# A change to a kernel

A Trainium2 kernel in Tile for eight cores. Each change is traced through the code before it is run; then its result is given, and at the end why.

## The inputs

From the reference program:

~~~python
D_MODEL = 1024
BATCH = 1
SEQ = 1024
DEPTH = 1
CHUNK = 64
HEAD_DIM = 64
SB_HEADS = 8
SB_WIDTH = SB_HEADS * HEAD_DIM
SW_Q_HEADS = 8
SW_KV_HEADS = 2
SW_GROUP = SW_Q_HEADS // SW_KV_HEADS
SW_WIDTH = SW_Q_HEADS * HEAD_DIM
SW_KV_WIDTH = SW_KV_HEADS * HEAD_DIM
WINDOW = 128
WINDOW_CHUNKS = WINDOW // CHUNK
Q_BLOCK = 128
N_BRANCH = 2
IN_WIDTH = 3 * SB_WIDTH + SW_WIDTH + 2 * SW_KV_WIDTH + N_BRANCH * D_MODEL
IN_SPLITS = (SB_WIDTH, 2 * SB_WIDTH, 3 * SB_WIDTH,
             3 * SB_WIDTH + SW_WIDTH,
             3 * SB_WIDTH + SW_WIDTH + SW_KV_WIDTH,
             3 * SB_WIDTH + SW_WIDTH + 2 * SW_KV_WIDTH,
             3 * SB_WIDTH + SW_WIDTH + 2 * SW_KV_WIDTH + D_MODEL)
PEER_HEADS = 8
PEER_NKEYS = 128
PEER_EXPERTS = PEER_NKEYS * PEER_NKEYS
PEER_QDIM = 256
PEER_HALF = PEER_QDIM // 2
PEER_TOPK = 16
PEER_BLOCK = 128
RMS_EPS = 1e-6
kernel_name = 'hybrid_sb_swa_peer_adaln_block'
_drawn_inputs = setup_float32
def setup_float32(seed: int = 0) -> dict:
    key = jax.random.key(0)
    ks = jax.random.split(key, 16)
    f32 = jnp.float32
    d = D_MODEL
    return {
        'x': jax.random.normal(ks[0], (BATCH, SEQ, d), f32),
        'c': jax.random.normal(ks[1], (BATCH, d), f32),
        'w_ada': jax.random.normal(ks[2], (DEPTH, d, 6 * d), f32) * d ** -0.5,
        'b_ada': jax.random.normal(ks[3], (DEPTH, 6 * d), f32) * 0.01,
        'norm1_g': 1.0 + 0.02 * jax.random.normal(ks[4], (DEPTH, d), f32),
        'w_in': jax.random.normal(ks[5], (DEPTH, d, IN_WIDTH), f32) * d ** -0.5,
        'sb_proj': jax.random.normal(ks[6], (DEPTH, SB_WIDTH, d), f32) * SB_WIDTH ** -0.5,
        'sw_proj': jax.random.normal(ks[7], (DEPTH, SW_WIDTH, d), f32) * SW_WIDTH ** -0.5,
        'sw_sinks': jax.random.normal(ks[8], (DEPTH, SW_Q_HEADS), f32),
        'w_out': jax.random.normal(ks[9], (DEPTH, d, d), f32) * d ** -0.5,
        'norm2_g': 1.0 + 0.02 * jax.random.normal(ks[10], (DEPTH, d), f32),
        'peer_wq': jax.random.normal(ks[11], (DEPTH, d, PEER_HEADS * PEER_QDIM), f32) * d ** -0.5,
        'peer_sub_keys': jax.random.normal(ks[12], (DEPTH, PEER_HEADS, 2, PEER_NKEYS, PEER_HALF), f32) * PEER_HALF ** -0.5,
        'peer_u': jax.random.normal(ks[13], (DEPTH, PEER_EXPERTS, d), f32) * d ** -0.5,
        'peer_v': jax.random.normal(ks[14], (DEPTH, PEER_EXPERTS, d), f32) * PEER_HEADS ** -0.5,
        'final_g': 1.0 + 0.02 * jax.random.normal(ks[15], (d,), f32),
    }
def setup_float32(seed=0):
    import zlib
    import numpy as np
    out = dict(_drawn_inputs(seed))
    spreads = {}
    factors = {'b_ada': 3.125,
     'norm1_g': 3.929,
     'sw_sinks': 187.392,
     'norm2_g': 10.487,
     'final_g': 22.541}
    for name, (base, spread) in spreads.items():
        noise = np.random.default_rng([zlib.crc32(name.encode()), seed]).standard_normal(out[name].shape)
        drawn = base * np.exp(spread * noise) if base else spread * noise
        out[name] = jnp.asarray(drawn.astype(out[name].dtype))
    for name, factor in factors.items():
        out[name] = (out[name] * factor).astype(out[name].dtype)
    return out
def setup_inputs():
    return {k: jnp.asarray(v).astype(jnp.bfloat16) for k, v in setup_float32(0).items()}
~~~

## The kernel

This version passes the check below.

~~~python
from concourse import mybir
import concourse.bass as bass
BF = mybir.dt.bfloat16
H = mybir.dt.float16
F = mybir.dt.float32
FR = mybir.dt.float32r
I32 = mybir.dt.int32
A = mybir.ActivationFunctionType
O = mybir.AluOpType
X = mybir.AxisListType.X
GROUPS = [list(range(8))]
NEG = -1.0e6
KB = 1024
CORES = ("core_a", "core_b", "hbm")
def input_shard_spec():
    return {
        "w_ada": (None, None, CORES),
        "b_ada": (None, CORES),
        "peer_u": (None, CORES, None),
        "peer_v": (None, CORES, None),
        "sw_sinks": (None, CORES),
    }
def kernel(tc, ins, outs):
    with tc.sbuf_pool(name="sb", bufs=1) as P, tc.psum_pool(name="ps", bufs=1) as PS:
        body(tc, ins, outs, P, PS)
def body(tc, ins, outs, P, PS, dbg=None, stop=None):
    nc = tc.nc
    v, s, g, pe = nc.vector, nc.scalar, nc.gpsimd, nc.tensor
    uid = [0]
    def T(shape, dt, kb, name):
        uid[0] += 1
        return P.tile(shape, dt, name=f"{name}_{uid[0]}", tag=f"{name}_{uid[0]}", offset=int(kb * KB))
    def PA(name, dt=F):
        return PS.tile([128, 1024], dt, name=name, tag="A", bufs=2)
    def PB(name, dt=F):
        return PS.tile([128, 512 if dt == F else 1024], dt, name=name, tag="B", bufs=2)
    def P1(name, tag, dt=F):
        return PS.tile([128, 512 if dt == F else 1024], dt, name=name, tag=tag, bufs=1)
    def exchange(out, in_, **kw):
        with tc.collective(replica_groups=GROUPS, shared_outs=[out], sems=1) as cc:
            (r,) = cc.sems
            inc = cc.remote_dma_broadcast_einops(out, in_, remote_sem=r, **kw)
            cc.wait_inc(r, inc, acquire=[out])
    ident = T([128, 128], BF, 168, "ident")
    identh = T([128, 128], H, 168.25, "identh")
    identf = T([128, 128], F, 168.5, "identf")
    sbmask = T([128, 128], BF, 169, "sbmask")
    swbias = T([128, 256], BF, 169.25, "swbias")
    iota_b = T([128, 128], BF, 169.75, "iota_b")
    modT = T([128, 8, 6], F, 170, "modT")
    smallv = T([128, 128], F, 170.25, "smallv")
    fg_b = T([128, 1024], BF, 170.75, "fg_b")
    g1_b = T([128, 1024], F, 172.75, "g1_b")
    E8 = T([8, 8, 128], FR, 176.75, "E8")
    x1 = T([128, 1024], F, 184.75, "x1")
    xown = T([128, 1024], BF, 188.75, "xown")
    nidx = T([128, 128], I32, 190.75, "nidx")
    payl = T([128, 50], I32, 191.25, "payl")
    gvec = T([128, 2, 8], F, 191.5, "gvec")
    pid = nc.sync.partition_id()
    kvh = pid // 4
    cvec = T([128, 8], BF, 166, "cvec")
    bada = T([1, 768], BF, 0, "bada")
    gb16 = T([8, 2, 128], BF, 1.5, "gb16")
    sink1 = T([128, 1], BF, 167.75, "sink1")
    wada = T([128, 8, 768], BF, 96, "wada")
    wb = T([128, 8, 640], BF, 128, "wb")
    nc.sync.dma_start(out=cvec[:], in_=ins["c"][0].rearrange("(p k) -> p k", k=8))
    nc.sync.dma_start(out=bada[:], in_=ins["b_ada"][:, :])
    wv = ins["w_ada"][0].rearrange("(p k) n -> p k n", k=8)
    for q in range(2):
        nc.sync.dma_start(out=wada[:, 4 * q:4 * q + 4, :], in_=wv[:, 4 * q:4 * q + 4, :])
    nc.sync.dma_start(out=gb16[:, 0, :], in_=ins["norm1_g"][0].rearrange("(k p) -> k p", p=128))
    nc.sync.dma_start(out=gb16[:, 1, :], in_=ins["norm2_g"][0].rearrange("(k p) -> k p", p=128))
    nc.sync.dma_start(out=sink1[:], in_=ins["sw_sinks"][0:1, 0:1].to_broadcast([128, 1]))
    wi = ins["w_in"][0].rearrange("(k p) n -> p k n", p=128)
    for hf in range(2):
        nc.sync.dma_start(out=xown[hf * 64:hf * 64 + 64, :], in_=ins["x"][0, bass.ds(pid * 64 + hf * 512, 64), :])
    cols = ((0, 64, pid * 64 + 1536), (64, 64, pid * 64), (128, 64, kvh * 64 + 2048), (192, 64, pid * 64 + 512),
            (256, 64, pid * 64 + 1024), (320, 64, kvh * 64 + 2176), (384, 128, pid * 128 + 2304), (512, 128, pid * 128 + 3328))
    for c0, n, src in cols[:4]:
        nc.sync.dma_start(out=wb[:, :, c0:c0 + n], in_=wi[:, :, bass.ds(src, n)])
    onesf = T([128, 128], F, 4, "onesf")
    zc = T([128, 128], F, 4.5, "zc")
    mf = T([128, 128], F, 5, "mf")
    iot = T([128, 128], F, 5.5, "iot")
    d0 = T([128, 256], F, 6, "d0")
    d1 = T([128, 256], F, 7, "d1")
    slopes = T([128, 8], F, 2.25, "slopes")
    slope = T([128, 1], F, 2.5, "slope")
    nhalf = smallv[:, 112:113]
    g.memset(nhalf, -0.5)
    g.memset(onesf[:], 1.0)
    g.affine_select(identf[:], onesf[:], pattern=[[-1, 128]], compare_op=O.is_equal, fill=0.0, base=0, channel_multiplier=1)
    v.tensor_copy(ident[:], identf[:])
    v.tensor_copy(identh[:], identf[:])
    g.memset(zc[:], 0.0)
    g.affine_select(mf[:], zc[:], pattern=[[-1, 128]], compare_op=O.is_gt, fill=NEG, base=0, channel_multiplier=1)
    v.tensor_copy(sbmask[:], mf[:])
    g.iota(iot[:], pattern=[[1, 128]], base=0, channel_multiplier=0, allow_small_or_imprecise_dtypes=True)
    v.tensor_copy(iota_b[:], iot[:])
    v.tensor_copy(E8[:], identf[0:8, 0:8].unsqueeze(2).to_broadcast([8, 8, 128]))
    for h in range(8):
        g.memset(slopes[:, h:h + 1], -8.0 * 2.0 ** (-(h + 1)))
    nc.sync.dma_start(out=slope[:], in_=slopes[:, bass.ds(pid, 1)])
    g.iota(nidx[:], pattern=[[1, 128]], base=0, channel_multiplier=0)
    off = 0
    for a in range(8):
        n = 16 // (a + 1)
        g.iota(payl[:, off:off + n], pattern=[[1, n]], base=16 * a, channel_multiplier=0)
        off += n
    g.iota(payl[:, 42:50], pattern=[[16, 8]], base=128, channel_multiplier=0)
    with tc.high_priority(offset=-300):
        g.iota(d0[:], pattern=[[-1, 256]], base=128, channel_multiplier=1, allow_small_or_imprecise_dtypes=True)
        v.tensor_scalar(d1[:], d0[:], -1.0, None, op0=O.mult)
        v.tensor_tensor(d0[:], d0[:], d1[:], O.max)
        v.tensor_scalar(d0[:], d0[:], slope[:, 0:1], None, op0=O.mult)
        v.memset(d0[0:64, 0:64], NEG)
        v.memset(d0[0:64, 192:256], NEG)
        v.memset(d0[64:128, 0:128], NEG)
        v.tensor_copy(swbias[:], d0[:])
    csf = T([128, 8], F, 166.25, "csf")
    csh = T([128, 8], H, 166.5, "csh")
    one1 = T([1, 1], H, 166.75, "one1")
    mymod = T([128, 6], F, 167, "mymod")
    s.activation(csf[:], cvec[:], A.Silu)
    v.tensor_copy(csh[:], csf[:])
    v.memset(one1[:], 1.0)
    ps_m = PB("ps_m")
    for j in range(6):
        for k in range(8):
            pe.matmul(ps_m[:, j:j + 1], wada[:, k, j * 128:(j + 1) * 128], csh[:, k:k + 1], start=(k == 0), stop=False)
        pe.matmul(ps_m[:, j:j + 1], bada[0:1, j * 128:(j + 1) * 128], one1[:], start=False, stop=True)
    v.tensor_copy(mymod[:], ps_m[:, 0:6])
    exchange(modT[:], mymod[:], repeat="R p j -> S p R j")
    mod = modT[:].rearrange("p r j -> p (r j)")
    ps_g = PB("ps_g", BF)
    for i in range(2):
        pe.transpose(ps_g[:, i * 8:i * 8 + 8], gb16[0:8, i, :], ident[0:8, 0:8])
    v.tensor_copy(gvec[:].rearrange("p a k -> p (a k)"), ps_g[:, 0:16])
    a1, a2 = smallv[:, 32:40], smallv[:, 40:48]
    v.scalar_tensor_tensor(a1, mod[:, 8:16], 1.0, gvec[:, 0, :], O.add, O.mult)
    v.scalar_tensor_tensor(a2, mod[:, 32:40], 1.0, gvec[:, 1, :], O.add, O.mult)
    ssc = smallv[:, 0:2]
    xn1 = T([128, 1024], H, 8, "xn1")
    hown = [T([128, 4, 128], H, 80 + n, "hown") for n in range(2)]
    hT = [T([128, 8, 4, 128], H, 112 + 8 * n, "hT") for n in range(2)]
    s.activation(xn1[:], xown[:], A.Square, scale=1.0 / 32.0, accum_out=ssc[:, 0:1])
    v.tensor_scalar(ssc[:, 1:2], ssc[:, 0:1], 1e-6, None, op0=O.add)
    g.tensor_tensor(ssc[:, 1:2], ssc[:, 1:2], nhalf, O.pow)
    v.tensor_scalar(xn1[:], xown[:], ssc[:, 1:2], None, op0=O.mult)
    pxs = [P1("pxa", "C", H), P1("pxb", "D", H)]
    for n in range(2):
        for k in range(4):
            b = n * 4 + k
            pe.transpose(pxs[k % 2][:, b * 128:(b + 1) * 128], xn1[:, b * 128:(b + 1) * 128], identh[:])
    for n in range(2):
        for k in range(4):
            b = n * 4 + k
            src = pxs[k % 2][:, b * 128:(b + 1) * 128]
            if k % 2 == 0:
                v.tensor_scalar(hown[n][:, k, :], src, a1[:, b:b + 1], mod[:, b:b + 1], op0=O.mult, op1=O.add)
            else:
                s.activation(hown[n][:, k, :], src, A.Identity, bias=mod[:, b:b + 1], scale=a1[:, b:b + 1])
    with tc.collective(replica_groups=GROUPS, shared_outs=[hT[0][:], hT[1][:]], sems=2) as cc:
        incs = [cc.remote_dma_broadcast_einops(hT[n][:], hown[n][:], remote_sem=cc.sems[n], repeat="R p k t -> S p R k t") for n in range(2)]
        for n in range(2):
            cc.wait_inc(cc.sems[n], incs[n], acquire=[hT[n][:]])
    E = mybir.EngineType
    ordered = dict(engines={E.PE, E.DVE, E.Activation, E.Pool})
    with tc.manual_schedule(engines={E.SP}):
        v.tensor_copy(wb[0:1, 0, 256:257], hown[1][0:1, 0, 0:1])
        for c0, n, src in cols[4:]:
            nc.sync.dma_start(out=wb[:, :, c0:c0 + n], in_=wi[:, :, bass.ds(src, n)])
        urs = []
        uv = ins["peer_u"][0].rearrange("(a p) d -> p a d", p=128)
        def uload(q):
            ur = T([128, 4, 1024], BF, (64, 72, 56, 64)[q], "ur")
            if q < 3:
                g.tensor_copy(ur[0:1, 0, 0:1], hT[1][0:1, 0, 0, 0:1])
            nc.sync.dma_start(out=ur[:], in_=uv[:, 4 * q:4 * q + 4, :])
            urs.append(ur)
        uload(0)
        projs = [T([128, 4, 1024], BF, 138, "projs"), T([128, 4, 1024], BF, 176.75, "projs")]
        wo = T([128, 8, 1024], BF, 96, "wo")
        g.tensor_copy(projs[0][0:1, 0, 0:1], hT[1][0:1, 0, 0, 0:1])
        g.tensor_copy(wo[0:1, 0, 0:1], hT[1][0:1, 0, 0, 0:1])
        uload(1)
        for i, n in enumerate(("sb_proj", "sw_proj")):
            nc.sync.dma_start(out=projs[i][:], in_=ins[n][0].rearrange("(q p) n -> p q n", p=128))
        nc.sync.dma_start(out=wo[:], in_=ins["w_out"][0].rearrange("(k p) n -> p k n", p=128))
        uload(2)
        nc.sync.dma_start(out=fg_b[:], in_=ins["final_g"][:].unsqueeze(0).to_broadcast([128, 1024]))
    row8 = T([8, 128], FR, 167.5, "row8")
    ps_t2 = PB("ps_t2")
    pe.transpose(ps_t2[0:8, 0:128], mod[:, 16:24], identf[:])
    v.tensor_copy(row8[:], ps_t2[0:8, 0:128])
    for n in range(2):
        ps_g1 = PB("ps_g1")
        for a in range(4):
            pe.matmul(ps_g1[:, a * 128:(a + 1) * 128], E8[:, 4 * n + a, :], row8[:], start=True, stop=True)
        s.mul(g1_b[:, n * 512:(n + 1) * 512], ps_g1[:], 0.5)
    qT = T([128, 1024], FR, 148, "qT")
    kT = [T([128, 1024], FR, 184.75, "kT"), T([128, 1024], FR, 152, "kT")]
    v.memset(kT[0][64:128, :].bitcast(F), 0.0)
    v.memset(kT[1][0:64, :].bitcast(F), 0.0)
    warm = smallv[:, 26:27]
    with tc.manual_schedule(**ordered):
        pps = {}
        for n in (0, 1):
            pp = PA("pp")
            for i in (1, 0):
                pps[i, n] = pp[:, i * 512:(i + 1) * 512]
        for m in range(2):
            for n in (0, 1):
                for i in (1, 0):
                    for k in range(4):
                        pe.matmul(pps[i, n].rearrange("p (a t) -> p a t", a=8), wb[:, 4 * m + k, i * 128:(i + 1) * 128],
                                  hT[m][:, :, k, 64 * n:64 * n + 64], start=(m == 0 and k == 0), stop=(m == 1 and k == 3))
        s.activation(warm, nhalf, A.Softplus)
        for n in (0, 1):
            ns = slice(n * 512, (n + 1) * 512)
            v.tensor_copy(kT[1][64:128, ns], pps[1, n][64:128])
            v.tensor_copy(kT[0][0:64, ns], pps[1, n][0:64])
            s.copy(qT[:, ns], pps[0, n])
    def zmm(j, tag="A"):
        z = PA("z") if tag == "A" else PB("z")
        W = 128 * (j + 1)
        for n in range((W + 511) // 512):
            c0, c1 = n * 512, min(W, n * 512 + 512)
            pe.matmul(z[:, c0:c1], qT[:, j * 128:(j + 1) * 128], kT[1][:, c0:c1], start=True, stop=True, skip_group_check=True)
            if c1 == W:
                pe.matmul(z[:, W - 128:W], ident[:], sbmask[:], start=False, stop=True, skip_group_check=True)
        return z, W
    sinkc = smallv[:, 48:49]
    v.tensor_copy(sinkc, sink1[:])
    mx, nm, den, es = smallv[:, 56:64], smallv[:, 64:72], smallv[:, 72:80], smallv[:, 80:88]
    pw = T([128, 8, 256], H, 0, "pw")
    pT = T([128, 8, 256], H, 4, "pT")
    vt = T([128, 8, 128], H, 156, "vt")
    gss = [T([128, 8, 2, 64], H, 158 + 2 * n, "gs") for n in range(2)]
    grs = [T([128, 8, 2, 64], H, 162 + 2 * n, "gr") for n in range(2)]
    UTs = [T([128, 12, 8, 128], BF, 32, "UT"), T([128, 4, 8, 128], BF, 56, "UT")]
    def UT(e):
        return UTs[e // 12][:, e % 12]
    Ls, zs, ats, scs = {}, {}, {}, {}
    def first(j):
        off = 8 * KB + 512 * sum(range(j + 2, 9))
        z, W = zmm(j)
        Ls[j] = T([128, W], F, off / KB, "L")
        s.activation(Ls[j][:], z[:, 0:W], A.Softplus, scale=0.125)
    def scan(j):
        L = Ls[j]
        v.tensor_tensor_scan(L[:, ::-1], L[:, ::-1], L[:, ::-1], 0.0, O.add, O.max)
    def second(j):
        zs[j] = zmm(j, "A" if j > 3 else "B")
    def wsub(j):
        z, W = zs[j]
        L = Ls[j]
        v.scalar_tensor_tensor(L[:], z[:, 0:W], 0.125, L[:], O.mult, O.subtract)
    def expw(j):
        ats[j] = T([128, 128 * (j + 1)], H, (28.25, 27.75, 27, 26, 26.25, 24.75, 23, 21)[j], "at")
        s.activation(ats[j][:], Ls[j][:], A.Exp)
    pvs = {}
    def values(hf):
        pv = PA("pv")[:, 0:512]
        for m in range(2):
            for k in range(4):
                pe.matmul(pv.rearrange("p (a t) -> p a t", a=8), wb[:, 4 * m + k, 256:384], hT[m][:, :, k, 64 * hf:64 * hf + 64], start=(m == 0 and k == 0), stop=(m == 1 and k == 3))
        vT = T([128, 512], H, 95, "vT")
        s.copy(vT[:], pv)
        return vT
    def vturn(hf, vT):
        pv = PB("pv2", H)
        for a in range(4):
            pe.transpose(pv[:, a * 128:(a + 1) * 128], vT[:, a * 128:(a + 1) * 128], identh[:])
        v.tensor_copy(vt[:, 4 * hf:4 * hf + 4, :].rearrange("p a d -> p (a d)"), pv[:, 0:512])
    def window(q):
        scw = P1("scw", "DC"[q % 2])
        sv = scw[:].rearrange("p (a n) -> p a n", n=256)
        scs[q] = sv
        for b in range(2):
            a = 2 * q + b
            qb = qT[:, a * 128:(a + 1) * 128]
            if a == 0:
                pe.matmul(sv[:, b, 0:128], qb, kT[0][:, 0:128], start=True, stop=True, skip_group_check=True)
                pe.matmul(sv[:, b, 128:256], qb, kT[0][:, 0:128], start=False, stop=True, skip_group_check=True)
            else:
                pe.matmul(sv[:, b, :], qb, kT[0][:, (a - 1) * 128:(a + 1) * 128], start=(b == 0), stop=True, skip_group_check=True)
            pe.matmul(sv[:, b, :], ident[:], swbias[:], start=False, stop=True, skip_group_check=True)
    def wmax(q):
        sv = scs[q]
        if q == 0:
            v.memset(sv[:, 0, 0:128], 8 * NEG)
        hs = slice(2 * q, 2 * q + 2)
        v.tensor_reduce(mx[:, hs], sv[:, :, :], X, O.max)
        v.tensor_scalar(mx[:, hs], mx[:, hs], 0.125, sinkc, op0=O.mult, op1=O.max)
        v.tensor_scalar(nm[:, hs], mx[:, hs], -1.0, None, op0=O.mult)
    def wes(n):
        hs = (slice(0, 4), slice(6, 8), slice(4, 6))[n]
        s.activation(es[:, hs], nm[:, hs], A.Exp, bias=sinkc, scale=1.0)
    def wexp(q):
        for b in range(2):
            a = 2 * q + b
            s.activation(pw[:, a, :], scs[q][:, b, :], A.Exp, bias=nm[:, a:a + 1], scale=0.125, accum_out=den[:, a:a + 1])
    def wnorm(hf):
        hs = slice(hf * 4, hf * 4 + 4)
        v.tensor_tensor(den[:, hs], den[:, hs], es[:, hs], O.add)
        v.reciprocal(den[:, hs], den[:, hs])
        for a in range(hf * 4, hf * 4 + 4):
            (g if hf else v).tensor_scalar(pw[:, a, :], pw[:, a, :], den[:, a:a + 1], None, op0=O.mult)
    def wturn(hf):
        pt2 = PB("pt2", H)
        for b in range(8):
            pe.transpose(pt2[:, b * 128:(b + 1) * 128], pw[:, hf * 4 + b // 2, (b % 2) * 128:(b % 2 + 1) * 128], identh[:])
        v.tensor_copy(pT[:, hf * 4:hf * 4 + 4, :].rearrange("p a n -> p (a n)"), pt2[:])
    def turn(j):
        W = 128 * (j + 1)
        pt = PB("pt", H)
        for i in range(j + 1):
            pe.transpose(pt[:, i * 128:(i + 1) * 128], ats[j][:, i * 128:(i + 1) * 128], identh[:])
        atT = T([128, W], H, (30.75, 30.25, 29.5, 28.5, 9.5, 8, 29.5, 27.5)[j], "atT")
        (v.tensor_copy if j < 4 or j in (6, 4) else s.copy)(atT[:, 0:W], pt[:, 0:W])
        return atT
    def outs_sb(j, atT, py):
        for i in range(j + 1):
            pe.matmul(py[0:64, (j % 4) * 128:(j % 4 + 1) * 128], vt[:, i, 0:64], atT[:, i * 128:(i + 1) * 128], start=(i == 0), stop=(i == j))
    def outs_sw(hf, py):
        for a in range(hf * 4, hf * 4 + 4):
            o = py[64:128, (a % 4) * 128:(a % 4 + 1) * 128]
            if a > 0:
                pe.matmul(o, vt[:, a - 1, 64:128], pT[:, a, 0:128], start=True, stop=False)
            pe.matmul(o, vt[:, a, 64:128], pT[:, a, 128:256], start=(a == 0), stop=True)
    def gates(i):
        n, j = i // 2, i % 2
        pv = PA("pvg")[:, 0:512]
        for m in range(2):
            for k in range(4):
                pe.matmul(pv.rearrange("p (a t) -> p a t", a=8), wb[:, 4 * m + k, 384 + 128 * j:512 + 128 * j],
                          hT[m][:, :, k, 64 * n:64 * n + 64], start=(m == 0 and k == 0), stop=(m == 1 and k == 3))
        return pv
    def gates2(i, pv):
        n, j = i // 2, i % 2
        s.activation(gss[n][:, :, j, :], pv.rearrange("p (a t) -> p a t", a=8), A.Tanh, scale=0.5)
    def uturn(i, tag="C", eng=None):
        pu = PB("pu", BF) if tag == "B" else P1("pu", tag, BF)
        for k in range(8):
            pe.transpose(pu[:, k * 128:(k + 1) * 128], urs[i // 4][:, i % 4, k * 128:(k + 1) * 128], ident[:])
        dst = UT(i).rearrange("p k e -> p (k e)")
        if (eng or ("v" if i % 5 in (0, 2, 4) else "s")) == "v":
            v.tensor_copy(dst, pu[:])
        else:
            s.copy(dst, pu[:])
    wqs = [T([128, 8, 1024], BF, 64, "wq"), T([128, 8, 1024], BF, 96, "wq")]
    wqv = ins["peer_wq"][0].rearrange("(k p) n -> p k n", p=128)
    h2h = T([128, 2, 8, 64], H, 146, "h2h")
    evs = [T([128, 8, 8, 64], H, 80, "every"), T([128, 8, 8, 64], H, 128, "every")]
    gS = [T([128, 16, 512], H, 112, "gS"), T([128, 16, 512], H, 80, "gS")]
    ss2 = smallv[:, 88:92]
    def ysend(hf, py):
        yT = T([128, 512], H, 95, "yT")
        s.copy(yT[:], py[:])
        ybuf = T([128, 8, 64], H, 166, "ybuf")
        with tc.collective(replica_groups=GROUPS, shared_outs=[ybuf[:], grs[hf][:]], sems=2) as cc:
            i0 = cc.remote_dma_broadcast_einops(ybuf[:], yT[:].rearrange("p (a t) -> p a t", t=64), remote_sem=cc.sems[0], rearrange="R p S t -> S p R t")
            i1 = cc.remote_dma_broadcast_einops(grs[hf][:], gss[hf][:], remote_sem=cc.sems[1], rearrange="R p S j t -> S p R j t")
            cc.wait_inc(cc.sems[0], i0, acquire=[ybuf[:]])
            cc.wait_inc(cc.sems[1], i1, acquire=[grs[hf][:]])
        return ybuf
    def merge(hf, ybuf):
        ys = T([128, 2, 4, 64], H, 167, "ys")
        for i in range(2):
            yv = ybuf[64 * i:64 * i + 64].rearrange("p (q b) t -> p b q t", b=2)
            v.tensor_copy(ys[0:64, i], yv[:, 0])
            v.tensor_copy(ys[64:128, i], yv[:, 1])
        psm = PA("psm")
        for i in range(2):
            for r in range(8):
                for q in range(4):
                    pe.matmul(psm[:, i * 512 + r * 64:i * 512 + r * 64 + 64], projs[i][:, q, r * 128:(r + 1) * 128], ys[:, i, q, :], start=(q == 0), stop=(q == 3))
        if hf == 0:
            scan(5)
            wmax(2)
        mm = [T([128, 8, 64], F, 88 + 2 * i, "mm") for i in range(2)]
        mT = T([128, 8, 64], H, 92, "mT")
        for i in range(2):
            v.scalar_tensor_tensor(mm[i][:], grs[hf][:, :, i, :], 1.0, psm[:, i * 512:(i + 1) * 512].rearrange("p (r t) -> p r t", r=8), O.add, O.mult)
        v.tensor_tensor(mT[:], mm[0][:], mm[1][:], O.add)
        if hf == 0:
            scan(4)
        return mT
    def project(hf, mT):
        hs = slice(hf * 64, hf * 64 + 64)
        xn2 = T([128, 1024], H, 93, "xn2")
        for n in range(2):
            cs = slice(n * 512, n * 512 + 512)
            po = PB("pso")
            for k in range(8):
                pe.matmul(po[hs, :], mT[:, k, :], wo[:, k, cs], start=(k == 0), stop=(k == 7))
            v.tensor_tensor(x1[hs, cs], po[hs, :], g1_b[hs, cs], O.mult)
            v.tensor_tensor(x1[hs, cs], x1[hs, cs], xown[hs, cs], O.add)
            s.activation(xn2[hs, cs], x1[hs, cs], A.Square, scale=1.0 / 32.0, accum_out=ss2[hs, n:n + 1])
        return xn2
    def norm2(hf, xn2, fill=None, *args):
        hs = slice(hf * 64, hf * 64 + 64)
        rs = ss2[hs, 3:4]
        v.tensor_scalar(rs, ss2[hs, 0:1], ss2[hs, 1:2], 1e-6, op0=O.add, op1=O.add)
        g.tensor_tensor(rs, rs, smallv[hs, 112:113], O.pow)
        if fill is not None:
            fill(*args)
        for n in range(2):
            v.tensor_scalar(xn2[hs, n * 512:n * 512 + 512], x1[hs, n * 512:n * 512 + 512], rs, None, op0=O.mult)
    def h2turn(hf, xn2, tags="CD"):
        hs = slice(hf * 64, hf * 64 + 64)
        phs = [P1("ph", tags[0], H), P1("ph", tags[1], H)] if tags != "BB" else [PB("ph", H), PB("ph", H)]
        for k in range(8):
            pe.transpose(phs[k % 2][:, k * 64:(k + 1) * 64], xn2[hs, k * 128:(k + 1) * 128], identh[hs, hs])
        for k in range(8):
            src = phs[k % 2][:, k * 64:(k + 1) * 64]
            if k % 2 == 0:
                v.tensor_scalar(h2h[:, hf, k, :], src, a2[:, k:k + 1], mod[:, 24 + k:25 + k], op0=O.mult, op1=O.add)
            else:
                s.activation(h2h[:, hf, k, :], src, A.Identity, bias=mod[:, 24 + k:25 + k], scale=a2[:, k:k + 1])
        exchange(evs[hf][:], h2h[:, hf], repeat="R p k t -> S p R k t")
    def speer(hf, e):
        pS = PA("pS")
        for b in range(2):
            o = pS[:, b * 512:(b + 1) * 512].rearrange("p (r t) -> p r t", r=8)
            for k in range(8):
                pe.matmul(o, UT(e + b)[:, k, :], evs[hf][:, :, k, :], start=(k == 0), stop=(k == 7))
        s.activation(gS[hf][:, e:e + 2, :].rearrange("p e t -> p (e t)"), pS[:], A.Gelu)
    def wqload(q, dep):
        w = wqs[q // 2][:, :, (q % 2) * 512:(q % 2 + 1) * 512]
        g.tensor_copy(w[0:1, 0, 0:1], dep)
        nc.sync.dma_start(out=w, in_=wqv[:, :, q * 512:(q + 1) * 512])
    h = {}
    with tc.manual_schedule(engines={E.PE, E.DVE, E.Activation, E.Pool, E.SP}):
        first(3)
        first(2)
        scan(3)
        first(1)
        scan(2)
        first(0)
        scan(1)
        window(1)
        first(7)
        scan(0)
        wmax(1)
        second(3)
        first(6)
        wsub(3)
        window(0)
        second(2)
        first(5)
        wsub(2)
        wmax(0)
        second(1)
        first(4)
        wsub(1)
        second(0)
        wsub(0)
        vT = values(0)
        g0 = gates(0)
        wes(0)
        expw(3)
        expw(2)
        wexp(1)
        wexp(0)
        expw(1)
        expw(0)
        scan(7)
        vturn(0, vT)
        h[3] = turn(3)
        h[2] = turn(2)
        g1 = gates(1)
        wnorm(0)
        uturn(0, "C", "s")
        h[1] = turn(1)
        h[0] = turn(0)
        wturn(0)
        py = P1("py", "D")
        outs_sb(3, h[3], py)
        outs_sb(2, h[2], py)
        outs_sb(1, h[1], py)
        outs_sb(0, h[0], py)
        outs_sw(0, py)
        gates2(0, g0)
        gates2(1, g1)
        ybuf0 = ysend(0, py)
        uload(3)
        scan(6)
        uturn(1, "C", "s")
        second(7)
        window(2)
        window(3)
        second(6)
        uturn(2, "B", "s")
        wsub(7)
        wmax(3)
        wsub(6)
        expw(7)
        wes(1)
        wexp(3)
        uturn(3, "B", "s")
        mT = merge(0, ybuf0)
        expw(6)
        wes(2)
        wexp(2)
        h[7] = turn(7)
        uturn(4, "C", "s")
        xn2 = project(0, mT)
        second(5)
        vT = values(1)
        wnorm(1)
        norm2(0, xn2, wsub, 5)
        expw(5)
        second(4)
        uturn(5, "B", "s")
        h2turn(0, xn2, "DC")
        wsub(4)
        expw(4)
        h[6] = turn(6)
        uturn(6, "B", "v")
        vturn(1, vT)
        uturn(7, "C", "s")
        h[5] = turn(5)
        uturn(8, "D", "v")
        h[4] = turn(4)
        g2 = gates(2)
        uturn(9, "C", "s")
        wturn(1)
        gates2(2, g2)
        uturn(10, "D", "v")
        g3 = gates(3)
        uturn(11, "C", "s")
        gates2(3, g3)
        py = P1("py", "D")
        outs_sb(7, h[7], py)
        outs_sb(6, h[6], py)
        outs_sb(5, h[5], py)
        outs_sb(4, h[4], py)
        outs_sw(1, py)
        ybuf1 = ysend(1, py)
        for i in range(12, 16):
            uturn(i, "CBDB"[i % 4])
        for q in range(2):
            wqload(q, evs[0][0:1, 0, 0, 0:1])
        kraw = T([128, 16, 128], BF, 24, "kraw")
        nc.sync.dma_start(out=kraw[:], in_=ins["peer_sub_keys"][0].rearrange("h q n c -> n (h q) c"))
        for e in (0, 2):
            speer(0, e)
        mT = merge(1, ybuf1)
        speer(0, 4)
        xn2 = project(1, mT)
        for q in (2, 3):
            wqload(q, xn2[64:65, 0:1])
        norm2(1, xn2)
        speer(0, 6)
        h2turn(1, xn2)
        keyT = T([128, 16, 128], FR, 148, "keyT")
        for q in range(2):
            pk = P1("pk", "CD"[q], BF)
            for i in range(8):
                pe.transpose(pk[:, i * 128:(i + 1) * 128], kraw[:, q * 8 + i, :], ident[:])
            s.copy(keyT[:, q * 8:q * 8 + 8, :].rearrange("p a b -> p (a b)"), pk[:])
    for e in (8, 10, 12, 14):
        speer(0, e)
    if stop == "x1":
        for n_, t_ in (("d_x1", x1), ("d_q", qT), ("d_k", kT), ("d_gr", gr), ("d_yb", ybuf)):
            dbg(n_, t_)
        return
    qf = T([128, 16, 128], FR, 4, "qf")
    sc = T([128, 16, 128], F, 12, "sc")
    sci = sc[:].bitcast(I32)
    sc2 = T([128, 16, 128], F, 20, "sc2")
    tv = T([128, 8, 2, 16], F, 28, "tv")
    tvf = tv[:].rearrange("p h q a -> p (h q) a")
    for q in range(4):
        pq = PB("pq")
        for i in range(4):
            hp = q * 4 + i
            for k in range(8):
                pe.matmul(pq[:, i * 128:(i + 1) * 128].rearrange("p (f t) -> p f t", f=2), wqs[hp // 8][:, k, (hp % 8) * 128:(hp % 8 + 1) * 128], h2h[:, :, k, :], start=(k == 0), stop=(k == 7))
        s.copy(qf[:, q * 4:q * 4 + 4, :].rearrange("p a b -> p (a b)"), pq[:])
        psc = P1("psc", "CD"[q % 2])
        for i in range(4):
            hp = q * 4 + i
            pe.matmul(psc[:, i * 128:(i + 1) * 128], qf[:, hp, :], keyT[:, hp, :], start=True, stop=True)
        v.scalar_tensor_tensor(
            sci[:, q * 4:q * 4 + 4, :], psc[:].bitcast(I32).rearrange("p (a b) -> p a b", a=4), -128,
            nidx[:].unsqueeze(1).to_broadcast([128, 4, 128]), O.bitwise_and, O.bitwise_or)
        for hp in range(q * 4, q * 4 + 4):
            v.max(tvf[:, hp, 0:8], sc[:, hp, :])
            v.match_replace(sc2[:, hp, :], tvf[:, hp, 0:8], sc[:, hp, :], -1e30)
            v.max(tvf[:, hp, 8:16], sc2[:, hp, :])
    ii = T([128, 256], I32, 29, "ii")
    idxf = T([128, 8, 2, 16], F, 30, "idxf")
    v.tensor_single_scalar(ii[:], tv[:].bitcast(I32).rearrange("p h q a -> p (h q a)"), 127, O.bitwise_and)
    v.tensor_copy(idxf[:].rearrange("p h q a -> p (h q a)"), ii[:])
    cand = T([128, 8, 50], F, 4, "cand")
    cand2 = T([128, 8, 50], F, 5.75, "cand2")
    off = 0
    for a in range(8):
        n = 16 // (a + 1)
        v.tensor_tensor(cand[:, :, off:off + n], tv[:, :, 0, a:a + 1].to_broadcast([128, 8, n]), tv[:, :, 1, 0:n], O.add)
        off += n
    v.tensor_tensor(cand[:, :, 42:50], tv[:, :, 0, 8:16], tv[:, :, 1, 0:1].to_broadcast([128, 8, 8]), O.add)
    candi = cand[:].bitcast(I32)
    v.scalar_tensor_tensor(candi, candi, -256, payl[:].unsqueeze(1).to_broadcast([128, 8, 50]), O.bitwise_and, O.bitwise_or)
    bv = T([128, 8, 16], F, 7.5, "bv")
    for h in range(8):
        v.max(bv[:, h, 0:8], cand[:, h, :])
        v.match_replace(cand2[:, h, :], bv[:, h, 0:8], cand[:, h, :], -1e30)
        v.max(bv[:, h, 8:16], cand2[:, h, :])
    ex = T([128, 8, 16], F, 8, "ex")
    gd = smallv[:, 96:104]
    v.tensor_tensor(ex[:], bv[:], bv[:, :, 0:1].to_broadcast([128, 8, 16]), O.subtract)
    s.activation(ex[:], ex[:], A.Exp)
    v.tensor_reduce(gd, ex[:], X, O.add)
    v.reciprocal(gd, gd)
    ijg = T([128, 3, 128], F, 10.5, "ijg")
    v.tensor_tensor(ijg[:, 2, :].rearrange("p (h k) -> p h k", h=8), ex[:], gd.unsqueeze(2).to_broadcast([128, 8, 16]), O.mult)
    bi = T([128, 2, 128], I32, 8.5, "bi")
    rk = T([128, 2, 128], F, 9.5, "rk")
    bvi = bv[:].bitcast(I32).rearrange("p h k -> p (h k)")
    v.tensor_single_scalar(bi[:, 0, :], bvi, 0xF0, O.bitwise_and)
    v.tensor_single_scalar(bi[:, 1, :], bvi, 0x0F, O.bitwise_and)
    v.tensor_copy(rk[:], bi[:])
    sel = T([128, 16, 128], BF, 12, "sel")
    for w in range(2):
        rv = rk[:, w, :].rearrange("p (h k) -> p h k", h=8)
        for a in range(16):
            v.scalar_tensor_tensor(
                sel[:, a, :].rearrange("p (h k) -> p h k", h=8), rv, float(16 * a if w == 0 else a),
                idxf[:, :, w, a:a + 1].to_broadcast([128, 8, 16]), O.is_equal, O.mult)
        v.tensor_tensor(sel[:, 0:8, :], sel[:, 0:8, :], sel[:, 8:16, :], O.add)
        v.tensor_tensor(sel[:, 0:4, :], sel[:, 0:4, :], sel[:, 4:8, :], O.add)
        v.tensor_tensor(sel[:, 0:2, :], sel[:, 0:2, :], sel[:, 2:4, :], O.add)
        v.tensor_tensor(ijg[:, w, :], sel[:, 0, :], sel[:, 1, :], O.add)
    ijgT = T([128, 3, 128], F, 166, "ijgT")
    pij = PB("pij")
    for w in range(3):
        pe.transpose(pij[:, w * 128:(w + 1) * 128], ijg[:, w, :], identf[:])
    v.tensor_copy(ijgT[:].rearrange("p a b -> p (a b)"), pij[:, 0:384])
    Vs = [T([128, 8, 1024], BF, 64, "V"), T([128, 8, 1024], BF, 96, "V")]
    vv = ins["peer_v"][0].rearrange("(a p) d -> p a d", p=128)
    for q in range(4):
        nc.sync.dma_start(out=Vs[q // 2][:, (q % 2) * 4:(q % 2) * 4 + 4, :], in_=vv[:, q * 4:q * 4 + 4, :])
    grecv = [T([128, 8, 16, 64], H, 144, "grecv"), T([128, 8, 16, 64], H, 128, "grecv")]
    for hf in range(2):
        gsend = T([128, 8, 16, 64], H, 16 * hf, "gsend")
        gsv = gsend[:].rearrange("p s i t -> p (s i) t")
        for tg in range(16):
            oa = T([128, 4, 128], H, 160 + 1 * (tg % 3), "oa")
            ob = T([128, 4, 128], H, 163 + 1 * (tg % 3), "ob")
            for u in range(4):
                t = hf * 64 + tg * 4 + u
                v.tensor_scalar(oa[:, u, :], iota_b[:], ijgT[:, 0, t:t + 1], ijgT[:, 2, t:t + 1], op0=O.is_equal, op1=O.mult)
                (g if u % 2 else v).tensor_scalar(ob[:, u, :], iota_b[:], ijgT[:, 1, t:t + 1], None, op0=O.is_equal)
            pg = PB("pg1")
            for u in range(4):
                pe.matmul(pg[:, u * 128:(u + 1) * 128], ob[:, u, :], oa[:, u, :], start=True, stop=True)
            dst = gsv[:, :, tg * 4:tg * 4 + 4].rearrange("p n t -> p t n")
            s.copy(dst, pg[:].rearrange("p (t n) -> p t n", t=4))
        if hf == 0:
            exchange(grecv[0][:], gsend[:], rearrange="R p S i t -> S p R i t")
    for e in range(0, 16, 2):
        speer(1, e)
    exchange(grecv[1][:], gsend[:], rearrange="R p S i t -> S p R i t")
    ov = outs[0][0].rearrange("(h r t) d -> h t r d", r=8, h=2)
    def weigh(hf):
        for e in range(16):
            w = gS[hf][:, e, :].rearrange("p (r t) -> p r t", r=8)
            v.tensor_tensor(w, w, grecv[hf][:, :, e, :], O.mult)
    x2s = [T([128, 1024], F, 160, "x2")] * 2
    ofs = [T([128, 1024], BF, 164, "of")] * 2
    xgs = [T([128, 1024], F, 32, "xg")] * 2
    s3 = smallv[:, 104:112]
    oalls = [T([128, 8, 1024], BF, 40, "oall")] * 2
    def produce(hf, gq):
        ysend = T([128, 8, 2, 64], H, 8 * hf + 2 * gq, "ysend")
        yr = T([128, 8, 2, 64], H, 16 + 8 * hf + 2 * gq, "yr")
        for b in range(2):
            dt = 2 * gq + b
            pV = P1("pV", "CD"[b])
            for e in range(16):
                pe.matmul(pV[:], Vs[e // 8][:, e % 8, dt * 128:(dt + 1) * 128], gS[hf][:, e, :], start=(e == 0), stop=(e == 15))
            dst = ysend[:, :, b, :]
            src = pV[:].rearrange("p (r t) -> p r t", r=8)
            if b == 0:
                v.tensor_scalar(dst, src, mod[:, 40 + dt:41 + dt], None, op0=O.mult)
            else:
                s.activation(dst, src, A.Copy, scale=mod[:, 40 + dt:41 + dt])
        exchange(yr[:], ysend[:], rearrange="R p S k t -> S p R k t")
        return yr
    def consume(hf, gq, yr):
        hs = slice(hf * 64, hf * 64 + 64)
        cs = slice(gq * 256, (gq + 1) * 256)
        x2, of, xg, oall = x2s[hf], ofs[hf], xgs[hf], oalls[hf]
        for w in (4, 2, 1):
            v.tensor_tensor(yr[:, 0:w], yr[:, 0:w], yr[:, w:2 * w], O.add)
        po = PB("po", H)
        for b in range(2):
            pe.transpose(po[hs, b * 128:(b + 1) * 128], yr[:, 0, b, :], identh[:])
        v.tensor_tensor(x2[hs, cs], po[hs, 0:256], x1[hs, cs], O.add)
        s.activation(of[hs, cs], x2[hs, cs], A.Square, scale=1.0 / 32.0, accum_out=s3[hs, gq:gq + 1])
        v.tensor_tensor(xg[hs, cs], x2[hs, cs], fg_b[hs, cs], O.mult)
        if gq == 3:
            v.tensor_reduce(s3[hs, 4:5], s3[hs, 0:4], X, O.add)
            v.tensor_scalar(s3[hs, 4:5], s3[hs, 4:5], 1e-6, None, op0=O.add)
            g.tensor_tensor(s3[hs, 4:5], s3[hs, 4:5], smallv[hs, 112:113], O.pow)
            v.tensor_scalar(of[hs, 0:640], xg[hs, 0:640], s3[hs, 4:5], None, op0=O.mult)
            s.activation(of[hs, 640:1024], xg[hs, 640:1024], A.Copy, scale=s3[hs, 4:5])
            exchange(oall[hs], of[hs, :], repeat="R p n -> S p R n")
            nc.sync.dma_start(out=ov[hf], in_=oall[hs])
    weigh(0)
    with tc.manual_schedule(**ordered):
        held = None
        for hf in range(2):
            for gq in range(4):
                yr = produce(hf, gq)
                if held is not None:
                    consume(*held)
                else:
                    weigh(1)
                held = (hf, gq, yr)
        consume(*held)
~~~

## The check

Each version is built for the chip and then run in the instruction-level simulator with its race detector on. The run must end, and the outputs must be finite and agree with the reference within bounds. A version can fail by a data race, a semaphore race, a deadlock, NaN or inf, wrong values, a read of memory that it has not written, or a refusal by the build. The simulator fills memory that was never written with NaN and refuses most reads of bytes that still belong to an earlier tile. Tile gives a tile its slot at its first write; tiles of one tag take their slots in the order in which the code first writes them, while other ready work may be reordered; a deadlock over slots is found when the kernel is built.

## Change 1, to the kernel above

~~~diff
--- before.py
+++ after.py
@@ -240,9 +240,9 @@
     vt = T([128, 8, 128], H, 156, "vt")
     gss = [T([128, 8, 2, 64], H, 158 + 2 * n, "gs") for n in range(2)]
     grs = [T([128, 8, 2, 64], H, 162 + 2 * n, "gr") for n in range(2)]
-    UTs = [T([128, 12, 8, 128], BF, 32, "UT"), T([128, 4, 8, 128], BF, 56, "UT")]
+    UTs = [T([128, 4, 8, 128], BF, 32 + 8 * n, "UT") for n in range(4)]
     def UT(e):
-        return UTs[e // 12][:, e % 12]
+        return UTs[e // 4][:, e % 4]
     Ls, zs, ats, scs = {}, {}, {}, {}
     def first(j):
         off = 8 * KB + 512 * sum(range(j + 2, 9))
@@ -310,13 +310,13 @@
         for a in range(hf * 4, hf * 4 + 4):
             (g if hf else v).tensor_scalar(pw[:, a, :], pw[:, a, :], den[:, a:a + 1], None, op0=O.mult)
     def wturn(hf):
-        pt2 = PB("pt2", H)
+        pt2 = PA("pt2", H) if hf else PB("pt2", H)
         for b in range(8):
             pe.transpose(pt2[:, b * 128:(b + 1) * 128], pw[:, hf * 4 + b // 2, (b % 2) * 128:(b % 2 + 1) * 128], identh[:])
         v.tensor_copy(pT[:, hf * 4:hf * 4 + 4, :].rearrange("p a n -> p (a n)"), pt2[:])
-    def turn(j):
+    def turn(j, tag="B"):
         W = 128 * (j + 1)
-        pt = PB("pt", H)
+        pt = PB("pt", H) if tag == "B" else PA("pt", H)
         for i in range(j + 1):
             pe.transpose(pt[:, i * 128:(i + 1) * 128], ats[j][:, i * 128:(i + 1) * 128], identh[:])
         atT = T([128, W], H, (30.75, 30.25, 29.5, 28.5, 9.5, 8, 29.5, 27.5)[j], "atT")
@@ -331,9 +331,9 @@
             if a > 0:
                 pe.matmul(o, vt[:, a - 1, 64:128], pT[:, a, 0:128], start=True, stop=False)
             pe.matmul(o, vt[:, a, 64:128], pT[:, a, 128:256], start=(a == 0), stop=True)
-    def gates(i):
+    def gates(i, tag="A"):
         n, j = i // 2, i % 2
-        pv = PA("pvg")[:, 0:512]
+        pv = PA("pvg")[:, 0:512] if tag == "A" else PB("pvg")[:]
         for m in range(2):
             for k in range(4):
                 pe.matmul(pv.rearrange("p (a t) -> p a t", a=8), wb[:, 4 * m + k, 384 + 128 * j:512 + 128 * j],
@@ -351,7 +351,7 @@
             v.tensor_copy(dst, pu[:])
         else:
             s.copy(dst, pu[:])
-    wqs = [T([128, 8, 1024], BF, 64, "wq"), T([128, 8, 1024], BF, 96, "wq")]
+    wqs = [T([128, 8, 512], BF, kb, "wq") for kb in (72, 64, 96, 104)]
     wqv = ins["peer_wq"][0].rearrange("(k p) n -> p k n", p=128)
     h2h = T([128, 2, 8, 64], H, 146, "h2h")
     evs = [T([128, 8, 8, 64], H, 80, "every"), T([128, 8, 8, 64], H, 128, "every")]
@@ -430,9 +430,9 @@
                 pe.matmul(o, UT(e + b)[:, k, :], evs[hf][:, :, k, :], start=(k == 0), stop=(k == 7))
         s.activation(gS[hf][:, e:e + 2, :].rearrange("p e t -> p (e t)"), pS[:], A.Gelu)
     def wqload(q, dep):
-        w = wqs[q // 2][:, :, (q % 2) * 512:(q % 2 + 1) * 512]
+        w = wqs[q]
         g.tensor_copy(w[0:1, 0, 0:1], dep)
-        nc.sync.dma_start(out=w, in_=wqv[:, :, q * 512:(q + 1) * 512])
+        nc.sync.dma_start(out=w[:], in_=wqv[:, :, q * 512:(q + 1) * 512])
     h = {}
     with tc.manual_schedule(engines={E.PE, E.DVE, E.Activation, E.Pool, E.SP}):
         first(3)
@@ -511,52 +511,54 @@
         xn2 = project(0, mT)
         second(5)
         vT = values(1)
-        wnorm(1)
         norm2(0, xn2, wsub, 5)
         expw(5)
         second(4)
-        uturn(5, "B", "s")
+        g2 = gates(2, "B")
+        wnorm(1)
         h2turn(0, xn2, "DC")
         wsub(4)
+        h[6] = turn(6, "A")
         expw(4)
-        h[6] = turn(6)
-        uturn(6, "B", "v")
+        h[5] = turn(5, "A")
+        gates2(2, g2)
         vturn(1, vT)
-        uturn(7, "C", "s")
-        h[5] = turn(5)
-        uturn(8, "D", "v")
-        h[4] = turn(4)
-        g2 = gates(2)
-        uturn(9, "C", "s")
-        wturn(1)
-        gates2(2, g2)
-        uturn(10, "D", "v")
-        g3 = gates(3)
-        uturn(11, "C", "s")
-        gates2(3, g3)
         py = P1("py", "D")
         outs_sb(7, h[7], py)
+        g3 = gates(3, "B")
         outs_sb(6, h[6], py)
+        wturn(1)
+        h[4] = turn(4, "A")
+        gates2(3, g3)
         outs_sb(5, h[5], py)
+        outs_sw(1, py)
         outs_sb(4, h[4], py)
-        outs_sw(1, py)
         ybuf1 = ysend(1, py)
-        for i in range(12, 16):
-            uturn(i, "CBDB"[i % 4])
-        for q in range(2):
-            wqload(q, evs[0][0:1, 0, 0, 0:1])
+        uturn(5, "C", "v")
+        uturn(6, "B", "s")
+        uturn(7, "C", "v")
+        wqload(0, evs[0][0:1, 0, 0, 0:1])
+        speer(0, 0)
+        uturn(8, "B", "v")
+        uturn(9, "C", "v")
+        uturn(10, "B", "v")
+        uturn(11, "C", "s")
+        speer(0, 2)
+        uturn(12, "B", "v")
+        uturn(13, "C", "v")
+        mT = merge(1, ybuf1)
+        uturn(14, "B", "s")
+        uturn(15, "C", "s")
+        wqload(1, evs[0][0:1, 0, 0, 0:1])
         kraw = T([128, 16, 128], BF, 24, "kraw")
         nc.sync.dma_start(out=kraw[:], in_=ins["peer_sub_keys"][0].rearrange("h q n c -> n (h q) c"))
-        for e in (0, 2):
-            speer(0, e)
-        mT = merge(1, ybuf1)
         speer(0, 4)
         xn2 = project(1, mT)
         for q in (2, 3):
             wqload(q, xn2[64:65, 0:1])
+        speer(0, 6)
         norm2(1, xn2)
-        speer(0, 6)
-        h2turn(1, xn2)
+        h2turn(1, xn2, "DC")
         keyT = T([128, 16, 128], FR, 148, "keyT")
         for q in range(2):
             pk = P1("pk", "CD"[q], BF)
@@ -580,7 +582,7 @@
         for i in range(4):
             hp = q * 4 + i
             for k in range(8):
-                pe.matmul(pq[:, i * 128:(i + 1) * 128].rearrange("p (f t) -> p f t", f=2), wqs[hp // 8][:, k, (hp % 8) * 128:(hp % 8 + 1) * 128], h2h[:, :, k, :], start=(k == 0), stop=(k == 7))
+                pe.matmul(pq[:, i * 128:(i + 1) * 128].rearrange("p (f t) -> p f t", f=2), wqs[q][:, k, i * 128:(i + 1) * 128], h2h[:, :, k, :], start=(k == 0), stop=(k == 7))
         s.copy(qf[:, q * 4:q * 4 + 4, :].rearrange("p a b -> p (a b)"), pq[:])
         psc = P1("psc", "CD"[q % 2])
         for i in range(4):
~~~

### Trace

1. Hunks in order.
- `UTs` goes from 24 KiB + 8 KiB tiles to four 8 KiB tiles at 32, 40, 48, 56.
- `wturn(1)` takes its PSUM tile from tag A instead of B. `turn` and `gates` gain a tag choice.
- `wqs` goes from two 16 KiB tiles to four 8 KiB tiles at 72, 64, 96, 104. `wqload` writes tile `q`, and the query matmul reads `wqs[q]`.
- The block after `project(0, mT)` is reordered. `gates(2)` and `gates(3)` move to B, turns 6/5/4 to A, and `uturn` 5..15 are spread with new tags and engines. `speer(0, 0)` moves ahead of `uturn(8)` and `speer(0, 2)` ahead of `uturn(12)`, `speer(0, 6)` goes before `norm2(1)`, and `h2turn(1)` uses "DC".

2. `UT(e)` index. One e-slice is 8*128*2 = 2 KiB, so old e=5 sat at 32+10 = 42 and new e=5 is tile 1 (40) + 2 = 42. e=11: 54 and 48+6 = 54. e=15: 62 both ways. `speer` reads `UT(e)` and `UT(e+1)` separately, so pairs crossing tiles would not matter. Addresses are identical.

3. Does any UT tile start over live bytes? Only the tile at 56 shares with `ur` 2 (56..64). Its first write is `uturn(12)`. `ur` 2 is read by `uturn(8)`..`uturn(11)`, all earlier on PE. Closed. Later, `xg` at 32 and `oall` at 40..56 sit over tiles 0, 1 and 2, whose last readers are `speer(1, e)`, before `consume`.

4. `wqs` spaces. A tile is 8*512*2 = 8 KiB.
- q=0 at 72..80 lies on `ur` 1, last read by `uturn(7)`; `wqload(0, ...)` stands right after it.
- q=1 at 64..72 lies on `ur` 3 (`ur` 0 before it), last read by `uturn(15)`; `wqload(1, ...)` follows.
- q=2 and q=3 at 96..112 lie on `wo`, last read in `project(1)`; their loads follow.
No first write precedes the last reader of the bytes in code order, so the fixed order makes no slot cycle.

5. Columns. `wqload` puts columns q*512..q*512+511 into tile q. The matmul takes `wqs[q][:, k, i * 128:(i + 1) * 128]`, which is column q*512+i*128 = hp*128. hp=0 gives 0, hp=6 (q=1, i=2) gives 768, and hp=15 gives 1920. All agree with the old index. `w[0:1, 0, 0:1]` and `w[:]` have fitting shapes; the output is [128, 8, 512] as is the source. The DMA follows the Pool write of the same tile, an overlap that dependency tracking sees.

6. PSUM sizes. A slots are 4 KiB (two banks); a half-precision [128,1024] tile needs 2 KiB, and tag slots take the maximum. `wturn` fills eight 128-column blocks, 2 KiB, inside one bank. `PB("pvg")[:]` is 512 fp32, one bank, and `rearrange` applies to it. The Trainium skill's PSUM page limits one matmul output to 512 fp32 in one bank; each gate matmul has exactly 512.

7. Tag A by hand, two slots. After `merge(0)`: z5, pv(values 1), z4, pt6, pt5, pt2, pt4, pS0, pS2, psm.
- z5 is freed by `wsub(5)` in `norm2`, before `second(4)`.
- pv is freed by `s.copy(vT)`, so pt6 has a slot.
- z4 is freed by `wsub(4)`, placed before `turn(6, "A")`, so pt5 has a slot.
- pt2 needs the copy out of pt6, and pt4 the copy out of pt5; both are emitted earlier.
- psm needs the Gelu of `speer(0, 0)`, also earlier.
No holder is released by a later line.

8. Tag B: both `pso`, g2, pv2, g3, then the pu tiles of 6, 8, 10, 12, 14, and `pso` again. g2 is held until `gates2(2, g2)`. pv2 can use the second slot, and g3 comes after `gates2(2)`. While g3 is held, `wturn(1)` and `turn(4, "A")` use A, so B is not needed until `uturn(6)`, after `gates2(3)`. Is there a point with three live B tiles? None is found.

9. Tags C and D. `h2turn(0)` holds D and C and its readers come at once. `py` then takes D until the `yT` copy. `uturn` 5, 7, 9, 11, 13, 15 use C, each copied at once. `h2turn(1, xn2, "DC")` takes D after `py` and C after pu 15. `pk` follows on C, D.

10. Order within engines. VectorE: `wsub(4)`, copy 6, vt copy, pT copy, copy 4. ScalarE: `expw(4)`, copy 5, `gates2(2)`, `gates2(3)`, yT. PE: transposes 6 and 5, `vturn`, outs 7, gates 3, outs 6, `wturn`, 4, outs 5, `outs_sw`, outs 4. Every wait points to an earlier line, so no ring forms.

11. Are the inputs present when moved code reads them? `turn(6)` reads ats[6] from `expw(6)`, which was done before `turn(7)`. `turn(5)` has `expw(5)`, and `turn(4)` has `expw(4)`. `wnorm(1)` needs `wes(1)`, `wes(2)`, `wexp(3)` and `wexp(2)`, all earlier, and `wturn(1)` comes after it. `outs_sb(7)` and `outs_sw(1)` read `vt` 4..7 after `vturn(1)`, and `vt` 3 was written in the first half.

12. SBUF lifetimes of the turned tiles. atT6 at 29.5..31.25 covers atT2, atT1 and atT0, read by the first outs. atT5 8..9.5 and atT4 9.5..10.75 lie in L7 (8..12), finished at `expw(7)`. at4 26.25..27.5 covers at3 and at2, turned long before. `kraw` 24..28 covers at6, at5, at4 and part of atT7 (27.5), all read before it.

13. Written-bits in `py`. The Trainium skill's PSUM page says a start clears the whole bank over the quadrants written. `outs_sb` writes partitions 0..63 and `outs_sw` 64..127, so the new order (outs 5, `outs_sw`, outs 4) never clears the other half. Within a half, each column group ends before the next starts. `gates(3)` lies between whole groups and in another bank.

14. `speer(0, 0)` earlier: `gS[0]` at 112..128 lies on both `hT` tiles. The last `hT` reads are `gates(3)`, which precede it. It reads UT 0 and 1; `speer(0, 2)` reads 2 and 3, `speer(0, 4)` reads 4 and 5, and `speer(0, 6)` reads 6 and 7, all turned. `evs[0]` is acquired in `h2turn(0)`.

15. Collectives. Order is unchanged: evs[0], then ybuf1/grs[1], then evs[1]. gss[1] is written for j=0 and j=1 before `ysend(1)`. evs[1] at 128..136 lies on `wb`, finished at `gates(3)`. Pool blocks in `wqload(0)` on evs[0] arrival, and in `wqload(1)` on `uturn(15)`; `ysend(1)` is issued before both, so `merge(1)` does not hang on them. The collective helper's internal engine choice is not printed; the traced order needs nothing behind those waits.

16. `merge(1)` scratch: mm 88..92, mT 92..93 and xn2 93..95 do not touch evs[0] (80..88). vT(1) and yT(1) share 95, and `vturn(1)` reads vT before yT is written. For `norm2(1)` after `speer(0, 6)`, `wqload` only reads xn2 before the rewrite, a tracked order.

17. Weighing: no fault was found. The riskiest new access is the early first write of `gS[0]` in `speer(0, 0)`, closed by `g3 = gates(3, "B")` standing before it. Next is `wqload(0)` over `ur` 1, closed by `uturn(7, "C", "v")`. The forecast is a pass, with a small remainder for tag A holding mixed sizes and for unprinted collective details.

Verdict before the run: it passes the check (chance of passing: 88 in 100).

### Result

The version passed the check.

## Why change 1 passed

A near version deadlocked:

~~~text
concourse.bass_interp.DeadlockException: Deadlock detected!
Tile wq_61_395 (needed by I-1017, InstTensorCopy from kernel.py::434) is waiting for a slot of tag 'wq_61' (without tag= or offset=, a tile's tag is its name) of pool 'sb' (bufs=1); live tiles on the bytes of that tag's free slots: ur_87_612.
If tiles on the same bytes must be live at the same time, give one of them other bytes, for example with offset= or a larger ring window.
Core 0, ins I-1018, InstDMACopy from kernel.py::435 deadlocked waiting for instruction I-1017, InstTensorCopy from kernel.py::434 to complete in instruction I-1018
[cut]
~~~

From that version to this one (the hunks that bear on the fault; one other is left out):

~~~diff
--- before.py
+++ after.py
@@ -352,5 +352,5 @@
         else:
             s.copy(dst, pu[:])
-    wqs = [T([128, 8, 1024], BF, 64, "wq"), T([128, 8, 1024], BF, 96, "wq")]
+    wqs = [T([128, 8, 512], BF, kb, "wq") for kb in (72, 64, 96, 104)]
     wqv = ins["peer_wq"][0].rearrange("(k p) n -> p k n", p=128)
     h2h = T([128, 2, 8, 64], H, 146, "h2h")
@@ -431,7 +431,7 @@
         s.activation(gS[hf][:, e:e + 2, :].rearrange("p e t -> p (e t)"), pS[:], A.Gelu)
     def wqload(q, dep):
-        w = wqs[q // 2][:, :, (q % 2) * 512:(q % 2 + 1) * 512]
+        w = wqs[q]
         g.tensor_copy(w[0:1, 0, 0:1], dep)
-        nc.sync.dma_start(out=w, in_=wqv[:, :, q * 512:(q + 1) * 512])
+        nc.sync.dma_start(out=w[:], in_=wqv[:, :, q * 512:(q + 1) * 512])
     h = {}
     with tc.manual_schedule(engines={E.PE, E.DVE, E.Activation, E.Pool, E.SP}):
@@ -538,26 +538,26 @@
         uturn(6, "B", "s")
         uturn(7, "C", "v")
+        wqload(0, evs[0][0:1, 0, 0, 0:1])
         speer(0, 0)
-        for q in range(2):
-            wqload(q, evs[0][0:1, 0, 0, 0:1])
+        uturn(8, "B", "v")
+        uturn(9, "C", "v")
+        uturn(10, "B", "v")
+        uturn(11, "C", "s")
+        speer(0, 2)
+        uturn(12, "B", "v")
+        uturn(13, "C", "v")
+        mT = merge(1, ybuf1)
+        uturn(14, "B", "s")
+        uturn(15, "C", "s")
+        wqload(1, evs[0][0:1, 0, 0, 0:1])
         kraw = T([128, 16, 128], BF, 24, "kraw")
         nc.sync.dma_start(out=kraw[:], in_=ins["peer_sub_keys"][0].rearrange("h q n c -> n (h q) c"))
-        uturn(8, "B", "v")
-        uturn(9, "C", "v")
-        speer(0, 2)
-        uturn(10, "B", "v")
-        uturn(11, "C", "s")
-        mT = merge(1, ybuf1)
         speer(0, 4)
         xn2 = project(1, mT)
         for q in (2, 3):
             wqload(q, xn2[64:65, 0:1])
-        uturn(12, "C", "s")
         speer(0, 6)
-        uturn(13, "D", "v")
         norm2(1, xn2)
-        uturn(14, "C", "s")
         h2turn(1, xn2, "DC")
-        uturn(15, "B", "s")
         keyT = T([128, 16, 128], FR, 148, "keyT")
         for q in range(2):
~~~

The easiest place to break is the Pool marker write in `wqload`, which gives a `wq` tile its slot over bytes where a `ur` tile is still live. In this version `wqload(0, ...)` takes 72..80 KiB after `uturn(7, "C", "v")`, the last reader of the second `ur`. `wqload(1, ...)` takes 64..72 only after `uturn(15, "C", "s")`, the last reader of the fourth `ur`.

The near version had one 16 KiB tile at 64..80, first written just after `speer(0, 0)`. The message says `wq_61` waits while `ur_87` is live on its bytes. The first three `ur` tiles are numbered before `wq_61`, so `ur_87` is the one that `uload(3)` puts at 64. Its readers are `uturn(12)` to `uturn(15)`, and there `uturn(15, "B", "s")` followed `h2turn(1, xn2, "DC")`.

That turn needs `norm2(1, xn2)`, whose `g.tensor_tensor(rs, ...)` stands behind the stuck Pool copy, in an order the manual schedule fixes. The message names the slot wait and the DMA behind it; the rest of the ring is read from the code. Splitting the tile frees the first load from `ur_87`, and moving the turns before `wqload(1, ...)` breaks the ring. The rule that a tile gets its slot at its first write comes from the stated check, and the message shows it.

On a chip. No chip run of this version is shown, and a pass in the simulator leaves that open.

The trace in hindsight. The forecast was right. Step 4 decided it: it puts `wqload(0)` over `ur` 1 after `uturn(7)` and `wqload(1)` over `ur` 3 after `uturn(15)`. Step 17 ranked the early `gS[0]` write as riskiest, while the near version broke on the `ur` 3 bytes that step 4 had closed.

Step 12 is false in two extents. "covers at3 and at2": at4 is 26.25..27.5, at3 26..27 and at2 27..27.75, so each is covered only in part. "covers at6": at6 is 23..24.75 and `kraw` starts at 24, so only 0.75 KiB is shared. Neither changes the finding.

Step 15 rested on the collective helper's unprinted engine choice; the pass settles that doubt for the simulator, as it does tag A's mixed sizes.

To carry over. When a load's first write is moved earlier in a manually ordered schedule, list every tile live on its full byte range and check that each last reader comes before that write, or at least does not depend on it or on work queued behind it on the same engine.
